# A change to a kernel

A Trainium2 kernel in Tile. Each change is traced through the code before it is run; then its result is given, and at the end why.

## The inputs

From the reference program:

~~~python
D_MODEL = 1024
BATCH = 1
SEQ = 256
DEPTH = 2
N_MIXERS = 2
N_A = (DEPTH + 1) // 2
N_B = DEPTH // 2
D_FF = 2816
LRU_WIDTH = D_MODEL
LRU_HEADS = 16
LRU_HEAD_DIM = LRU_WIDTH // LRU_HEADS
LRU_C = 8.0
CONV_WIDTH = 4
SG_WIDTH = D_MODEL
SG_HEADS = 8
SG_HEAD_DIM = SG_WIDTH // SG_HEADS
CHUNK = 128
NORM_EPS = 1e-6
N_META = 16
ATT_HEAD_DIM = 64
ATT_HEADS = D_MODEL // ATT_HEAD_DIM
ATT_KV_HEADS = ATT_HEADS // 8
ATT_WIDTH = ATT_HEADS * ATT_HEAD_DIM
ATT_KV_WIDTH = ATT_KV_HEADS * ATT_HEAD_DIM
WINDOW = 128
ATT_BLOCK = 128
ROT_DIM = ATT_HEAD_DIM // 4
ROPE_THETA = 500000.0
M_HEADS = 4
M_V_DIM = D_MODEL // M_HEADS
M_QK_DIM = M_V_DIM // 2
M_WIDTH = M_HEADS * M_V_DIM
M_QK_WIDTH = M_HEADS * M_QK_DIM
CHUNK_2 = 64
CONV_K = 4
MIX_WIDTH = ATT_WIDTH + M_WIDTH
SPLIT_SIZES = (ATT_WIDTH, ATT_KV_WIDTH, ATT_KV_WIDTH, ATT_WIDTH,
               M_QK_WIDTH, M_QK_WIDTH, M_WIDTH, M_HEADS, M_HEADS, M_WIDTH, M_WIDTH)
IN_WIDTH = sum(SPLIT_SIZES)
EPS = 1e-6
def setup_inputs(seed=0):
    out = dict(first_inputs(seed))
    for name, value in second_inputs(seed + 1).items():
        if name != "x":
            out[name + "_2"] = value
    return out
def setup_inputs(seed=0):
    import zlib
    import numpy as np
    out = dict(_drawn_inputs(seed))
    spreads = {}
    factors = {'rec_gate_a_b': 8.0,
     'rec_gate_x_b': 8.0,
     'sg_v_norm': 3.509,
     'norm_g_2': 8.0,
     'attn_q_norm_g_2': 8.0,
     'attn_k_norm_g_2': 8.0,
     'attn_sink_2': 8.0,
     'mlstm_conv_b_2': 46.096,
     'mlstm_b_i_2': 64.0,
     'mlstm_out_norm_g_2': 8.0}
    for name, (base, spread) in spreads.items():
        noise = np.random.default_rng([zlib.crc32(name.encode()), seed]).standard_normal(out[name].shape)
        drawn = base * np.exp(spread * noise) if base else spread * noise
        out[name] = __import__('jax').numpy.asarray(drawn.astype(out[name].dtype))
    for name, factor in factors.items():
        out[name] = (out[name] * factor).astype(out[name].dtype)
    return out
~~~

## The kernel

This version passes the check below. Parts that the changes do not touch are left out, as marked.

~~~python
import math
from contextlib import ExitStack
import numpy as np
import concourse.bass as bass
import concourse.tile as tile
from concourse import mybir
F32 = mybir.dt.float32
F32R = mybir.dt.float32r
AF = mybir.ActivationFunctionType
ALU = mybir.AluOpType
PSUM = bass.MemoryType.PSUM
P = 128
D = 1024
ND = 8
SEQ = 256
NMETA = 16
L2 = NMETA + SEQ
DFF = 2816
NF = DFF // P
EPS = 1e-6
NEG = -1e30
OFF_AQ, OFF_AK, OFF_AV, OFF_AG = 0, 1024, 1152, 1280
OFF_MQ, OFF_MK, OFF_MV = 2304, 2816, 3328
OFF_MI, OFF_MF, OFF_MO, OFF_MG = 4352, 4356, 4360, 5384
def _head_pair(i, base):
    return ((base + 64 * i, 64, 0), (base + 64 * (i + 8), 64, 64))
def _straight(start):
    return ((start, P, 0),)
def _plan_in(n):
    head = [(j, k) for j in range(2) for k in range(6)] + [(j, k) for j in range(2) for k in (6, 7)]
    return head + [(j, k) for j in range(2, n) for k in range(8)]
def _plan_out(nk, together, first):
    head = [(j, k) for j in range(together) for k in range(first)]
    head += [(j, k) for j in range(together) for k in range(first, nk)]
    return head + [(j, k) for j in range(together, ND) for k in range(nk)]
_REC_ORDER = [(1, 0), (1, 1)]
for _i in range(6):
    _REC_ORDER += [(0, _i), (1, _i + 2)]
_REC_ORDER += [(0, 6), (0, 7)]
_SG_ORDER = [(1, _i) for _i in range(8)] + [(0, _i) for _i in range(8)]
_FFN_ORDER = [(_g, _f) for _f in range(NF) for _g in range(2)]
# ... lines 42 to 44 left out
for _i in range(8):
    _ORDER_2 += [("mo", _i), ("mg", _i)]
_ORDER_2 += [("ag", _i) for _i in range(8)]
_BASE_2 = {"ak": OFF_AK, "av": OFF_AV, "mq": OFF_MQ, "mk": OFF_MK, "mv": OFF_MV, "mo": OFF_MO, "mg": OFF_MG}
_FFN_IN, _MIX_IN, _IN_2 = (_plan_in(len(o)) for o in (_FFN_ORDER, _SG_ORDER, _ORDER_2))
_FFN_OUT, _MIX_OUT, _OUT_2 = _plan_out(NF, 0, 0), _plan_out(8, 6, 4), _plan_out(16, 4, 8)
def _cols_2(kind, i):
    if kind == "mi":
        return ((OFF_MI, 4, 0), (OFF_MF, 4, 32))
    if kind in ("aq", "ag"):
        return _head_pair(i, OFF_AQ if kind == "aq" else OFF_AG)
    return ((_BASE_2[kind] + P * i, P, 0),)
def _phases():
    out = []
    def add(name, layer, plan, rows, cols):
        out.append((name, layer, [(rows(k), cols(j)) for j, k in plan]))
    tile_ = lambda i: _straight(P * i)
    def ffn(name, l):
        add(name + "_w_in", l, _FFN_IN, tile_, lambda j: _straight(DFF * _FFN_ORDER[j][0] + P * _FFN_ORDER[j][1]))
        add(name + "_w_out", l, _FFN_OUT, tile_, tile_)
    for l in range(2):
        ffn("ffn1", l)
        name, order = (("rec", _REC_ORDER), ("sg", _SG_ORDER))[l]
        add(name + "_w_in", 0, _MIX_IN, tile_, lambda j, order=order: _straight(D * order[j][0] + P * order[j][1]))
        add(name + "_w_out", 0, _MIX_OUT, tile_, tile_)
        ffn("ffn2", l)
    for l in range(2):
        add("w_in_2", l, _IN_2, tile_, lambda j: _cols_2(*_ORDER_2[j]))
        add("w_out_2", l, _OUT_2, lambda k: _straight(D + P * k) if k < 8 else _head_pair(k - 8, 0), tile_)
    return out
def _stream_units():
    units = []
    for name, layer, blocks in _phases():
        units += [(name, layer, blocks[b : b + 8]) for b in range(0, len(blocks), 8)]
    return units
def _n_k(unit):
    return len(unit[2])
def _chunks(units):
    sizes, out, u = [1, 1, 1, 1], [], 0
    while u < len(units):
        n = sizes.pop() if sizes else 2
        out.append(list(range(u, min(u + n, len(units)))))
        u += n
    return out
def _pack_unit(inputs, unit):
    name, layer, blocks = unit
    w = inputs[name][layer]
    out = np.zeros((P, len(blocks), P), np.float32)
    for k, (rows, cols) in enumerate(blocks):
        for r0, rn, rd in rows:
            for c0, cn, cd in cols:
                out[rd : rd + rn, k, cd : cd + cn] = w[r0 : r0 + rn, c0 : c0 + cn]
    return out
def _pack_gates(x):
    out = np.zeros((P, 16, P), np.float32)
    for g, name in enumerate(("rec_gate_a_w", "rec_gate_x_w")):
        for i in range(8):
            for j in range(2):
                out[64 * j : 64 * j + 64, 8 * g + i, 64 * j : 64 * j + 64] = x[name][0][2 * i + j]
    return out.reshape(P, 16 * P)
def _pack_stream(inputs):
    units = _stream_units()
    parts = []
    for chunk in _chunks(units):
        blocks = [_pack_unit(inputs, units[u]).reshape(P, -1) for u in chunk]
        parts.append(np.concatenate(blocks, axis=1).reshape(-1))
    return np.concatenate(parts)
_PAR = [
    ("ffn1_norm", 16), ("mix_norm", 16), ("ffn2_norm", 16), ("final_norm", 8), ("norm_g_2", 16),
    ("conv_w", 32), ("conv_b", 8), ("gate_a_b", 8), ("gate_x_b", 8), ("lambda", 8), ("v_norm", 8),
    ("q_g", 2), ("k_g", 2), ("mconv_w", 64), ("mconv_b", 16), ("b_if", 2), ("out_g", 16),
    ("sink", 32), ("sink3", 4),
# ... lines 117 to 121 left out
_PAR_W = _o
def _cols(a):
    return np.ascontiguousarray(np.asarray(a).reshape(-1, P).T)
def _pack_params(x):
    v = {}
    for n in ("ffn1_norm", "mix_norm", "ffn2_norm", "final_norm", "norm_g_2"):
        v[n] = _cols(x[n])
    v["conv_w"] = _cols(x["rec_conv_w"])
    v["conv_b"] = _cols(x["rec_conv_b"])
    v["gate_a_b"] = _cols(x["rec_gate_a_b"])
    v["gate_x_b"] = _cols(x["rec_gate_x_b"])
    v["lambda"] = _cols(x["rec_lambda"])
    v["v_norm"] = _cols(x["sg_v_norm"])
    v["q_g"] = np.concatenate([x["attn_q_norm_g_2"].T] * 2, axis=0)
    v["k_g"] = np.concatenate([x["attn_k_norm_g_2"].T] * 2, axis=0)
    v["mconv_w"] = _cols(x["mlstm_conv_w_2"])
    v["mconv_b"] = _cols(x["mlstm_conv_b_2"])
    b_if = np.zeros((P, 2), np.float32)
    b_if[0:4] = x["mlstm_b_i_2"].T
    b_if[32:36] = x["mlstm_b_f_2"].T
    v["b_if"] = b_if
    v["out_g"] = _cols(x["mlstm_out_norm_g_2"])
    s = x["attn_sink_2"]
    by_pair = s.reshape(2, 2, 8).transpose(0, 2, 1).reshape(1, 32)
    v["sink"] = np.broadcast_to(by_pair, (P, 32))
    v["sink3"] = np.concatenate([np.repeat(s[l].reshape(2, 8).T, 16, axis=0) for l in range(2)], axis=1)
    return np.ascontiguousarray(np.concatenate([v[n] for n, _ in _PAR], axis=1))
_CONST = [
    ("ident", P), ("half", 2 * P), ("bo2", 2), ("m1", 128), ("m2", 256), ("m3", L2), ("cos", L2), ("sin", L2),
# ... lines 151 to 156 left out
_CONST_W = _o
def _pack_constants():
    v = {"ident": np.eye(P)}
    half = np.arange(P) // 64
    v["half"] = np.broadcast_to(np.concatenate([half == 0, half == 1])[None, :], (P, 2 * P))
    v["bo2"] = half[:, None] == np.arange(2)[None, :]
    def mask(tq, nk):
        k = np.arange(nk)[None, :]
        t = tq[:, None]
        seen = ((k < NMETA) & (k <= t)) | ((k >= NMETA) & (k <= t) & (t - k < 128))
        return np.where(seen, 0.0, NEG)
    v["m1"] = mask(np.arange(128), 128)
    v["m2"] = mask(128 + np.arange(128), 256)
    v["m3"] = mask(256 + np.arange(128) % 16, L2)
    inv = np.float32(500000.0) ** (-np.arange(0, 16, 2, dtype=np.float32) / np.float32(16))
    ang = (np.arange(L2, dtype=np.float32)[:, None] * inv.astype(np.float32)[None, :]).astype(np.float64)
    c, s = np.cos(ang).T, np.sin(ang).T
    cos, sin = np.ones((P, L2)), np.zeros((P, L2))
    for b in (0, 64):
        cos[b : b + 8], cos[b + 8 : b + 16] = c, c
        sin[b : b + 8], sin[b + 8 : b + 16] = -s, s
    v["cos"], v["sin"] = cos, sin
    sel = np.zeros((P, 4 * P))
    for h in range(4):
        sel[h, h * P : (h + 1) * P] = 1.0
    v["sel"] = sel
    v["sel3"] = np.arange(P)[:, None] - 112 == np.arange(P)[None, :] % 16
    return np.ascontiguousarray(np.concatenate([np.asarray(v[n], np.float32) for n, _ in _CONST], axis=1))
HOP = 0.15
SETS = {AF.Silu: "silu", AF.Gelu_apprx_tanh: "gelu", AF.Exp: "exp", AF.Sqrt: "sqrt", AF.Ln: "ln"}
class _Event:
    def __init__(self, n=1):
        self.n, self.t, self.value = n, 0.0, None
    def set(self, now, value=None):
        self.n -= 1
        self.t = max(self.t, now)
        if value is not None:
            self.value = value
    @property
    def done(self):
        return self.n <= 0
class _Task:
    def __init__(self, gen, prio, ready):
        self.gen, self.prio, self.ready, self.desc = gen, prio, ready, None
class _Issue:
    AHEAD = 1.0
    MARGIN = 0.5
    SWITCH = 1.28
    patience = 0.0
    KEEP = 3
    def __init__(self):
        self.clk = dict.fromkeys("TAVP", 0.0)
        self.tasks, self.now, self.set = [], 0.0, None
        self.free = {"ps": 8, "e": 8, "ee": 2, "att": 3, "m": 2}
        self.mm = 0
    def spawn(self, gen, prio=5):
        t = _Task(gen, prio, self.now)
        t.desc = next(gen, None)
        if t.desc is not None:
            self.tasks.append(t)
    def give(self, name, n=1):
        if name in ("mm", "aux"):
            self.mm -= n if name == "mm" else 0
            name = "ps"
        self.free[name] += n
    def can_take(self, name, n):
        if name == "aux":
            return self.free["ps"] - n >= max(0, self.KEEP - self.mm)
        return self.free[name] >= n
    def option(self, t):
        d = t.desc
        while isinstance(d, _Event):
            if not d.done:
                return None
            t.ready = max(t.ready, d.t)
            self.now = t.ready
            d = t.desc = t.gen.send(None)
        if callable(d[0]):
# ... lines 235 to 238 left out
            d = t.desc = d[1:]
        need = d[2] if len(d) > 2 else {}
        if not all(self.can_take(k, n) for k, n in need.items()):
            return None
        best = None
        for e in d[0]:
            cost = d[1][e] if isinstance(d[1], dict) else d[1]
            s = max(self.clk[e], t.ready + HOP)
            fn = d[3] if len(d) > 3 else None
            if e == "T":
                s = max(self.clk[e], t.ready + self.MARGIN)
            if e == "A" and fn is not None and SETS.get(fn) not in (None, self.set):
                if self.limit - t.ready < self.patience:
                    continue
# ... lines 253 to 255 left out
        if best is None:
            return None
        p = t.prio() if callable(t.prio) else t.prio
        return (*best, p)
    def issue(self, t, e, end):
        d = t.desc
        for k, n in (d[2] if len(d) > 2 else {}).items():
            self.free["ps" if k == "aux" else k] -= n
        if e == "A" and len(d) > 3 and SETS.get(d[3]) is not None:
            self.set = SETS[d[3]]
        self.clk[e] = end
        t.ready = self.now = end
        try:
            t.desc = t.gen.send(e)
        except StopIteration:
            self.tasks.remove(t)
    def step(self, limit):
        best, self.limit = {}, limit
        for t in list(self.tasks):
# ... lines 275 to 280 left out
                continue
            e, s, end, p = o
            if e == "T" and s > max(self.clk["T"], limit - self.AHEAD):
                continue
            late = max(0.0, s - self.clk[e] - 0.15)
            key = (late, p, end)
            if e not in best or key < best[e][0]:
                best[e] = (key, s, end, t)
        for e in sorted(best, key=lambda e: best[e][1]):
            key, s, end, t = best[e]
            if s <= limit:
                self.issue(t, e, end)
                return True
        return False
    def run(self):
        while self.step(self.clk["T"] + self.AHEAD):
            pass
    def until(self, done):
        limit = self.clk["T"] + self.AHEAD
        while not done():
            if not self.step(limit):
                limit += 0.2
                if limit > self.clk["T"] + 500.0:
                    raise RuntimeError([(t.gen.__qualname__, t.desc) for t in self.tasks])
def _a(n, aps=0):
    return 0.1 + 0.000833 * n + 0.093 * aps
def _v(n):
    return 0.07 + 0.00104 * n
def _v2(n):
    return 0.07 + 0.00052 * n
class _Kernel(_Issue):
    RING = 6
    RAW = 3
    T_BUFS = 76
    def __init__(self, tc, es, stream, xT, metaT, par, const, wsT, gates, bs, out):
        super().__init__()
        self.tc, self.nc = tc, tc.nc
        self.out_d, self.stream = out, stream
        self.sb = es.enter_context(tc.tile_pool(name="sb", bufs=1))
        self.ps = es.enter_context(tc.tile_pool(name="ps", bufs=1, space=PSUM))
        self.n = 0
        self.units = _stream_units()
        self.chunks = _chunks(self.units)
        self.next_unit = self.next_hi = self.next_lo = self.next_chunk = 0
        self.left = []
        self.raw, self.w, self.stream_off, self.dma = {}, {}, 0, 0.0
        self.used, self.hi_ready, self.lo_ready = {}, {}, {}
        self.xT_d, self.metaT_d, self.par_d, self.const_d, self.wsT_d, self.gates_d, self.bs_d = xT, metaT, par, const, wsT, gates, bs
    def name(self, s):
        self.n += 1
        return f"{s}{self.n}"
    def t(self, w=L2, dt=F32, rows=P):
        return self.sb.tile([rows, w], dt, tag="t", bufs=self.T_BUFS, name=self.name("t"))
    def e(self, w, rows=P):
        return self.sb.tile([rows, w], F32, tag="e", bufs=8, name=self.name("e"))
    def small(self, w, tag="s", bufs=40):
        return self.sb.tile([P, w], F32, tag=tag, bufs=bufs, name=self.name("s"))
    def wide(self, dt=F32, rows=P):
        return self.sb.tile([rows, D], dt, tag="wide", bufs=4, name=self.name("wide"))
    def aux(self):
        return self.ps.tile([P, 512], F32, tag="ps", bufs=8, name=self.name("aux"))
    def p(self, name, j=0, n=1):
        o, _ = _PAR_OFF[name]
        return self.par[:, o + j : o + j + n]
    def c(self, name):
        o, w = _CONST_OFF[name]
        return self.const[:, o : o + w]
    def can_load(self):
        c = self.next_chunk
        return c < len(self.chunks) and (c < self.RAW or self.chunks[c - self.RAW][-1] < self.next_lo)
    def load_chunk(self):
        ids = self.chunks[self.next_chunk]
        self.next_chunk += 1
        w = sum(_n_k(self.units[u]) * P for u in ids)
        raw = self.sb.tile([P, 2 * D], F32, tag="raw", bufs=self.RAW, name=self.name("raw"))
        src = self.stream[self.stream_off : self.stream_off + P * w].rearrange("(p w) -> p w", p=P)
        self.nc.sync.dma_start(raw[:, :w], src)
        self.stream_off += P * w
        self.dma = max(self.dma, self.now) + P * w * 4 / 350e3
        o = 0
        for u in ids:
            n = _n_k(self.units[u]) * P
            self.raw[u] = (raw[:, o : o + n], self.dma + 2.0)
            o += n
    def urgency(self, u):
        return 0 if u - self.next_unit < 2 else 3 if u - self.next_unit < 4 else 8
    def hi_parts(self):
        for u in range(len(self.units)):
            def ready(u=u):
                if u not in self.raw or (u >= self.RING and u - self.RING not in self.used):
                    return None
                return max(self.raw[u][1], self.used.get(u - self.RING, 0.0))
            n = _n_k(self.units[u]) * P
            yield (ready, "A", _a(n))
            src = self.raw[u][0]
            hi = self.sb.tile([P, D], F32R, tag="wh", bufs=self.RING, name=self.name("wh"))
            lo = self.sb.tile([P, D], F32R, tag="wl", bufs=self.RING, name=self.name("wl"))
            self.nc.scalar.activation(hi[:, :n], src, AF.Copy)
            self.w[u] = (hi, lo, src)
            self.hi_ready[u] = self.now
            self.next_hi = u + 1
    def lo_parts(self):
        for u in range(len(self.units)):
            n = _n_k(self.units[u]) * P
            yield (lambda u=u: self.hi_ready.get(u), "V", _v(n))
            hi, lo, src = self.w[u]
            self.nc.vector.tensor_tensor(lo[:, :n], src, hi[:, :n].bitcast(F32), ALU.subtract)
            self.lo_ready[u] = self.now
            self.raw.pop(u)
            self.next_lo = u + 1
            while self.can_load():
                self.load_chunk()
    def start_weights(self):
        for _ in range(self.RAW):
            self.load_chunk()
        self.spawn(self.hi_parts(), lambda: self.urgency(self.next_hi))
        self.spawn(self.lo_parts(), lambda: self.urgency(self.next_lo))
    def next_block(self):
        u, left = self.next_unit, self.left
        if not left:
            self.until(lambda: u in self.lo_ready)
            self.clk["T"] = max(self.clk["T"], self.lo_ready[u])
            self.left = left = list(range(_n_k(self.units[u])))
        i = left.pop(0)
        s = slice(i * P, i * P + P)
        hi, lo, _ = self.w[u]
        if not left:
            self.w.pop(u)
            self.next_unit += 1
        return hi[:, s], lo[:, s], None if left else u
    def mm3(self, out, wh, wl, xh, xl, start, stop):
        mm = self.nc.tensor.matmul
        mm(out, lhsT=wh, rhs=xh, start=start, stop=False)
        mm(out, lhsT=wl, rhs=xh, start=False, stop=False)
        mm(out, lhsT=wh, rhs=xl, start=False, stop=stop)
    def products(self, plan, rhs, evict, spans=None, prio=2):
        count, banks = {}, {}
        for j, _ in plan:
            count[j] = count.get(j, 0) + 1
        for b, (j, k) in enumerate(plan):
            start = j not in banks
            if start:
                self.until(lambda: self.free["ps"] > 0)
                self.free["ps"] -= 1
                self.mm += 1
                banks[j] = self.ps.tile([P, 512], F32, tag="ps", bufs=8, name=self.name("mm"))
            count[j] -= 1
            self.until(lambda: rhs[k].done)
            wh, wl, u = self.next_block()
            xh, xl = rhs[k].value
            c0 = spans(j) if spans else 0
            n = xh.shape[1] - c0
            o = banks[j][:, :n]
            self.clk["T"] = max(self.clk["T"], rhs[k].t) + 3 * (0.0025 + n / 2400)
            self.mm3(o, wh, wl, xh[:, c0:], xl[:, c0:], start, count[j] == 0)
            if u is not None:
                self.used[u] = self.clk["T"]
            if count[j] == 0:
                self.now = self.clk["T"] + 0.2
                self.spawn(evict(j)(o), prio)
            if b % 2:
                self.run()
        self.run()
    def split(self, src, ev, n):
        hi, lo = self.t(n, F32R), self.t(n, F32R)
        e = yield ("A", _a(n))
        self.nc.scalar.activation(hi, src, AF.Copy)
        yield ("V", _v(n))
        self.nc.vector.tensor_tensor(lo, src, hi.bitcast(F32), ALU.subtract)
        ev.set(self.now, (hi, lo))
    def copy(self, out, src, n):
        e = yield ("AV", {"A": _a(n), "V": _v(n)})
        if e == "A":
            self.nc.scalar.copy(out, src)
        else:
            self.nc.vector.tensor_copy(out, src)
    def feed(self, src, g, ev, n):
        hi, lo = self.t(n, F32R), self.t(n, F32R)
        yield ("A", _a(n, 1))
        self.nc.scalar.activation(hi, src, AF.Copy, scale=g)
        yield ("V", _v(n) + 0.06)
        self.nc.vector.scalar_tensor_tensor(lo, src, g, hi.bitcast(F32), ALU.mult, ALU.subtract)
        ev.set(self.now, (hi, lo))
    def add_square(self, acc, src, d, n):
        tile_, first, all_ = acc
        if d == 0:
            yield ("A", _a(n))
            self.nc.scalar.activation(tile_, src, AF.Square)
            first.set(self.now)
        else:
            sq = self.t(n)
            yield ("A", _a(n))
            self.nc.scalar.activation(sq, src, AF.Square)
            yield first
            yield ("V", _v(n))
            self.nc.vector.tensor_tensor(tile_, tile_, sq, ALU.add)
        all_.set(self.now)
    def new_acc(self, n):
        return self.t(n), _Event(), _Event(ND)
    def events(self, n=ND):
        return [_Event() for _ in range(n)]
    def blocks(self, n):
        return (0, P) if n == SEQ else (0, P, L2 - P)
    def token_sums(self, ps, src, n, rhs):
        w = rhs.shape[1]
        for j, s in enumerate(self.blocks(n)):
            self.nc.tensor.matmul(ps[:, w * j : w * j + w], lhsT=src[:, s : s + P], rhs=rhs, start=True, stop=True)
    def power(self, x, n):
        yield ("P", 0.3 + 0.166 * n)
        self.nc.gpsimd.tensor_tensor(x, x, self.mhalf[:, :n], ALU.pow)
    def diagonal(self, dg, st, step, n):
        ident = self.c("ident")
        yield ("V", _v2(P) * 2 + (0.08 if n > SEQ else 0.0))
        for j, s in enumerate(self.blocks(n)):
            if j < 2:
                o, i = dg[:, s : s + P], ident
            else:
                o, i = dg[:, 2 * P : n], ident[:, 112:P]
            self.nc.vector.tensor_scalar(o, i, st[:, step * j : step * j + 1], None, ALU.mult)
    def spread(self, st, n, out):
        dg = self.t(n)
        yield from self.diagonal(dg, st, 1, n)
        yield ("T", 0.46, {"aux": 1})
        ps = self.aux()
        self.nc.tensor.matmul(ps[:, :n], lhsT=self.ones, rhs=dg, start=True, stop=True)
        yield from self.copy(out, ps[:, :n], n)
        self.give("aux")
    def norm(self, acc, n, ev):
        nb = len(self.blocks(n))
        yield acc[2]
        yield ("T", 0.22 * nb, {"aux": 1})
        ps = self.aux()
        self.token_sums(ps, acc[0], n, self.ones[:, 0:1])
        st = self.small(nb)
        yield ("V", 0.1)
        self.nc.vector.tensor_scalar(st, ps[:, :nb], 1.0 / D, EPS, ALU.mult, ALU.add)
        self.give("aux")
        yield from self.power(st, nb)
        rb = self.t(n)
        yield from self.spread(st, n, rb)
        ev.set(self.now, (rb, st))
    def ffn(self, h, x, rb_ev, n, out_evict):
        nc = self.nc
        hid, sig = self.events(NF), self.events(NF)
        def gate(f):
            def run(o):
                yield rb_ev
                g, s = self.t(n), self.t(n)
                yield ("V", _v(n))
                nc.vector.tensor_tensor(g, o, rb_ev.value[0], ALU.mult)
                self.give("mm")
                yield ("A", _a(n), {}, AF.Silu)
                nc.scalar.activation(s, g, AF.Silu)
                sig[f].set(self.now, s)
            return run
        def up(f):
            def run(o):
                v = self.t(n)
                yield sig[f]
                yield ("V", _v(n))
                nc.vector.tensor_tensor(v, o, sig[f].value, ALU.mult)
                self.give("mm")
                yield from self.split(v, hid[f], n)
            return run
        self.products(_FFN_IN, x, lambda j: (gate, up)[_FFN_ORDER[j][0]](_FFN_ORDER[j][1]))
        def out(d):
            def run(o):
                y = self.t(n)
                yield ("V", _v(n))
                nc.vector.scalar_tensor_tensor(y, o, 0.5, rb_ev.value[0], ALU.mult, ALU.mult)
                self.give("mm")
                yield ("V", _v(n))
                nc.vector.tensor_tensor(h[d], h[d], y, ALU.add)
                yield from out_evict(d)
            return run
        self.products(_FFN_OUT, hid, out, prio=1)
    def next_feed(self, h, gname, goff, n):
        x, acc, rb = self.events(), self.new_acc(n), _Event()
        def ev(d):
            yield from self.feed(h[d], self.p(gname, goff + d), x[d], n)
            yield from self.add_square(acc, h[d], d, n)
            if d == ND - 1:
                self.spawn(self.norm(acc, n, rb), 1)
        return x, rb, ev
    def mixer_out(self, h, rhs, out_evict):
        def out(d):
            def run(o):
                yield ("V", _v(SEQ))
                self.nc.vector.tensor_tensor(h[d], h[d], o, ALU.add)
                self.give("mm")
                yield from out_evict(d)
            return run
        self.products(_MIX_OUT, rhs, out, prio=1)
    def conv4(self, v, xp, n, w, off, step, b):
        nc = self.nc
        yield ("A", _a(n, 2))
        nc.scalar.activation(v, xp[:, 0:n], AF.Identity, scale=self.p(w, off), bias=b)
        for k in range(1, 4):
            yield ("V", _v(n) + 0.06)
            nc.vector.scalar_tensor_tensor(v, xp[:, k : k + n], self.p(w, off + step * k), v, ALU.mult, ALU.add)
    def gelu_evict(self, rb_ev, n, then):
        def run(o):
            v, y = self.t(n), self.t(n)
            yield rb_ev
            yield ("V", _v(n))
            self.nc.vector.tensor_tensor(v, o, rb_ev.value[0], ALU.mult)
            self.give("mm")
            yield ("A", _a(n), {}, AF.Gelu_apprx_tanh)
            self.nc.scalar.activation(y, v, AF.Gelu_apprx_tanh)
            yield from then(y)
        return run
    def rec_mixer(self, h, x, rb_ev, out_evict):
        nc, n = self.nc, SEQ
        gates = [self.wide(), self.wide()]
        for g in range(2):
            nc.sync.dma_start(gates[g], self.gates_d[:, g * D : g * D + D])
        hs, yh = self.events(), self.events()
        def r_evict(i):
            def run(o):
                xp, v = self.t(n + 4), self.t(n)
                nc.gpsimd.memset(xp[:, 0:3], 0.0)
                yield rb_ev
                yield ("V", _v(n))
# ... lines 604 to 638 left out
            return run
        group = [_Event(4), _Event(4)]
        def product(k):
            def run(y):
                yield hs[k]
                yield ("V", _v(n))
                nc.vector.tensor_tensor(y, y, hs[k].value, ALU.mult)
                yield from self.split(y, yh[k], n)
            return run
        self.patience = 8.0
        self.products(_MIX_IN, x, lambda j: (
            r_evict(_REC_ORDER[j][1]) if _REC_ORDER[j][0] else self.gelu_evict(rb_ev, n, product(_REC_ORDER[j][1]))
        ))
        self.until(lambda: yh[0].done)
        self.patience = 0.0
        self.mixer_out(h, yh, out_evict)
    def sg_mixer(self, h, x, rb_ev, out_evict):
        nc, n = self.nc, SEQ
        acc, rv_ev = self.new_acc(n), _Event()
        sgp, ug = self.events(), self.events()
        wsT, bs = self.wide(), self.wide()
        nc.gpsimd.dma_start(wsT, self.wsT_d)
        nc.gpsimd.dma_start(bs, self.bs_d)
        for i in range(8):
            s = wsT[:, i * P : i * P + P]
            nc.gpsimd.affine_select(s, s, [[1, P]], ALU.is_ge, 0.0, base=0, channel_multiplier=-1)
        self.spawn(self.norm(acc, n, rv_ev), 1)
        def head(i):
            def run(v):
                yield from self.add_square(acc, v, i, n)
                yield rv_ev
                yield ("V", _v(n) + 0.06)
                nc.vector.scalar_tensor_tensor(v, v, self.p("v_norm", i), rv_ev.value[0], ALU.mult, ALU.mult)
                yield ("T", 0.22, {"aux": 1})
                ps = self.aux()
                for c in range(2):
                    nc.tensor.transpose(ps[:, c * P : c * P + P], v[:, c * P : c * P + P], self.c("ident"))
                vt = self.t(n)
                yield from self.copy(vt, ps[:, :n], n)
                self.give("aux")
                yield ("T", 0.44, {"aux": 1})
                ps = self.aux()
                s = slice(i * P, i * P + P)
                for c in range(2):
                    o = ps[:, c * P : c * P + P]
                    nc.tensor.matmul(o, lhsT=vt[:, c * P : c * P + P], rhs=wsT[:, s], start=True, stop=True)
                sg = self.t(n)
                yield ("V", _v(n))
                nc.vector.tensor_tensor(
                    sg.rearrange("p (c q) -> p c q", c=2), ps[:, :n].rearrange("p (c q) -> p c q", c=2),
                    bs[:, s].unsqueeze(1).to_broadcast([P, 2, P]), ALU.add,
                )
                self.give("aux")
                sgp[i].set(self.now, sg)
            return run
        def product(k):
            def run(y):
                yield sgp[k]
                yield ("V", _v(n))
                nc.vector.tensor_tensor(y, y, sgp[k].value, ALU.mult)
                yield from self.split(y, ug[k], n)
            return run
        self.products(_MIX_IN, x, lambda j: self.gelu_evict(rb_ev, n, (product, head)[_SG_ORDER[j][0]](_SG_ORDER[j][1])))
        self.mixer_out(h, ug, out_evict)
    def setup(self):
        nc, sb = self.nc, self.sb
        self.par = sb.tile([P, _PAR_W], F32, name="par")
        nc.scalar.dma_start(self.par, self.par_d)
        h = []
        for d in range(ND):
            t = self.t(SEQ)
            nc.scalar.dma_start(t, self.xT_d[d * P : d * P + P, :])
            h.append(t)
        self.now = 3.0
        self.start_weights()
        self.ones = sb.tile([P, P], F32, name="ones")
        nc.vector.memset(self.ones, 1.0)
        self.mhalf = sb.tile([P, 40], F32, name="mhalf")
        nc.gpsimd.memset(self.mhalf, -0.5)
        self.const = sb.tile([P, _CONST_W], F32, name="const")
        nc.scalar.dma_start(self.const, self.const_d)
        x, rb, ev = self.next_feed(h, "ffn1_norm", 0, SEQ)
        for d in range(ND):
            self.now = 5.0 + 0.4 * d
            self.spawn(ev(d), 1)
        self.spawn(self.parameters(), 9)
        return h, x, rb
    def parameters(self):
        nc = self.nc
        self.hb = self.sb.tile([P, 16], F32, name="hb")
        self.g4 = self.sb.tile([P, 16], F32, name="g4")
        self.nsink = self.sb.tile([P, 36], F32, name="nsink")
        self.sp2 = self.sb.tile([P, 8], F32, name="sp2")
        self.sp4 = self.sb.tile([P, 8], F32, name="sp4")
        self.sel = self.sb.tile([4, 4 * P], F32R, name="sel")
        lam = self.p("lambda", 0, 8)
        n, y, s, s2, r = (self.small(8) for _ in range(5))
        yield ("V", 0.4)
        nc.vector.tensor_copy(self.sel, self.c("sel")[:4])
        nc.vector.tensor_scalar(self.hb, self.p("gate_a_b", 0, 16), 0.5, None, ALU.mult)
        nc.vector.tensor_scalar(self.g4, self.p("out_g", 0, 16), 0.25, None, ALU.mult)
        nc.vector.tensor_scalar(self.nsink, self.p("sink", 0, 36), -1.0, None, ALU.mult)
        nc.vector.scalar_tensor_tensor(n, lam, -1.0, lam, ALU.mult, ALU.min)
        yield ("A", 0.2, {}, AF.Exp)
        nc.scalar.activation(y, n, AF.Exp)
        yield ("V", 2.0)
        nc.vector.tensor_scalar(s, y, 2.0, None, ALU.add)
        nc.vector.reciprocal(s, s)
        nc.vector.tensor_tensor(s, s, y, ALU.mult)
        nc.vector.tensor_tensor(s2, s, s, ALU.mult)
        nc.vector.tensor_scalar(r, s2, 1.0 / 15, 1.0 / 13, ALU.mult, ALU.add)
        for k in (11, 9, 7, 5, 3, 1):
            nc.vector.tensor_tensor(r, r, s2, ALU.mult)
            nc.vector.tensor_scalar(r, r, 1.0 / k, None, ALU.add)
        nc.vector.tensor_tensor(r, r, s, ALU.mult)
        nc.vector.tensor_scalar(n, lam, -1.0, 0.0, ALU.mult, ALU.max)
        nc.vector.scalar_tensor_tensor(self.sp2, r, 2.0, n, ALU.mult, ALU.add)
        nc.vector.tensor_scalar(self.sp4, self.sp2, -4.0, None, ALU.mult)
        nc.vector.tensor_scalar(self.sp2, self.sp2, -2.0, None, ALU.mult)
    def rope(self, out, src, n=L2):
        nc = self.nc
        sh, a = self.t(n), self.t(n)
        swap = [i + 8 if i < 8 else i - 8 if i < 16 else i for i in range(32)]
        yield ("V", _v(n))
        nc.vector.stream_shuffle(sh, src, swap)
        yield ("V", _v(n))
        nc.vector.tensor_tensor(a, src, self.c("cos"), ALU.mult)
        yield ("V", _v(n))
        nc.vector.tensor_tensor(sh, sh, self.c("sin"), ALU.mult)
        yield ("V", _v(n))
        nc.vector.tensor_tensor(out, a, sh, ALU.add)
    def softmax(self, scores, blocks, scale_cols, nsink, sink):
        nc = self.nc
        nh, nb = len(scores), len(blocks)
        w = blocks[-1][0] + blocks[-1][1]
        pt = [self.e(w) for _ in scores]
        mx, nm, es, dn = (self.small(nh * nb) for _ in range(4))
        for j in range(nh):
            for b, (a, bw, mask) in enumerate(blocks):
                yield ("V", _v(bw) + 0.06)
                nc.vector.tensor_tensor_reduce(
                    out=pt[j][:, a : a + bw], in0=scores[j][:, a : a + bw], in1=mask, scale=scale_cols[j][b], scalar=-3e38,
                    op0=ALU.add, op1=ALU.max, accum_out=mx[:, b * nh + j : b * nh + j + 1],
                )
            self.give("aux")
        yield ("V", 0.07 * 2 * nb)
        for b in range(nb):
            s = slice(b * nh, b * nh + nh)
            nc.vector.scalar_tensor_tensor(nm[:, s], mx[:, s], -1.0, nsink, ALU.mult, ALU.min)
            nc.vector.tensor_tensor(es[:, s], nm[:, s], sink, ALU.add)
        for j in range(nh):
            for b, (a, bw, _) in enumerate(blocks):
                k = b * nh + j
                yield ("A", _a(bw, 2), {}, AF.Exp)
# ... lines 793 to 800 left out
        for j in range(nh):
            for b, (a, bw, _) in enumerate(blocks):
                k = b * nh + j
                yield ("V", _v2(bw) + 0.06)
                nc.vector.tensor_scalar(pt[j][:, a : a + bw], pt[j][:, a : a + bw], dn[:, k : k + 1], None, ALU.mult)
        return pt
    def hybrid(self, l, h, x, rb_ev, out_evict):
        nc, n = self.nc, L2
        last = l == 1
        c0 = NMETA if last else 0
        no = n - c0
        ident = self.c("ident")
        k_ev, v_ev, m_ev, c_ev, rho_ev = (_Event() for _ in range(5))
        q_ev, q3_ev, sq3_ev, mv_ev = self.events(), _Event(8), _Event(8), [_Event(2) for _ in range(4)]
        st_ev = _Event(9)
        mqk = {(i, j): _Event() for i in range(4) for j in range(2)}
        to, gg = self.events(), self.events()
        att_ev = [_Event(2) for _ in range(8)]
        y_ev = self.events(16)
        q3, sq3 = self.t(P), self.t(P)
        self.until(lambda: self.can_take("aux", 1))
        self.free["ps"] -= 1
        stat = self.ps.tile([P, 512], F32, tag="ps", bufs=8, name=self.name("stat"))
        mva, mvb, mvc = self.wide(), self.wide(), self.wide(rows=NMETA)
        att = {}
        def att_tile(i):
            if i not in att:
                att[i] = self.t(n)
            return att[i]
        parts3 = ((0, P), (1, P), (2, NMETA))
        def gates_evict(o):
# ... lines 832 to 866 left out
            for k, w in parts3:
                nc.tensor.transpose(ps[:w, 4 * k : 4 * k + 4], c[:4, k * P : k * P + w], ident[:4, :4])
            for k, s in enumerate(self.blocks(n)):
                nc.tensor.transpose(ps[:, 16 + 4 * k : 20 + 4 * k], mm[:4, s : s + P], ident[:4, :4])
            cc = self.sb.tile([P, 12], F32, tag="cc", bufs=1, name=self.name("cc"))
            em = self.sb.tile([P, 12], F32, tag="em", bufs=1, name=self.name("em"))
# ... lines 873 to 910 left out
        def transposed(vz, ps):
            for k, w in parts3:
                nc.tensor.transpose(ps[:w, k * P : k * P + P], vz[:, k * P : k * P + w], ident)
# ... lines 914 to 952 left out
        def q_scales():
# ... lines 954 to 961 left out
            rho = self.sb.tile([P, 34], F32, tag="rho", bufs=1, name=self.name("rho"))
# ... lines 963 to 1071 left out
        def mqk_evict(i, is_k):
            ch = 4 * is_k + i
            def run(o):
                xp = self.sb.tile([P, n + 4], F32, tag="xp", bufs=3, name=self.name("xp"))
# ... lines 1076 to 1105 left out
        def mlstm(hd):
# ... lines 1107 to 1118 left out
            ee = self.sb.tile([P, mb[2][0] + P], F32, tag="ee", bufs=2, name=self.name("ee"))
# ... lines 1120 to 1146 left out
            for b, t0 in enumerate(self.blocks(n)):
                terms = [(a, w, s0, k0) for a, s0, w, k0 in mb if s0 <= t0 + P - 1 and k0 <= t0]
                for q, (a, w, s0, k0) in enumerate(terms):
                    nc.tensor.matmul(
                        out[2][:, b : b + 1], lhsT=ee[:w, a + t0 - k0 : a + t0 - k0 + P], rhs=self.ones[:w, 0:1],
                        start=q == 0, stop=q == len(terms) - 1,
                    )
            self.give("ee")
# ... lines 1155 to 1176 left out
            ps = self.aux()
            self.token_sums(ps, sq[0], n, self.ones[:, 0:1])
            yield ("V", 0.2)
            nc.vector.scalar_tensor_tensor(r2, ps[:, 0:3], 1.0 / 256, r2, ALU.mult, ALU.mult)
# ... lines 1181 to 1188 left out
            ps = self.aux()
            nc.tensor.matmul(ps[:, :n], lhsT=self.ones, rhs=dg, start=True, stop=True)
            for j in range(2):
                yield ("V", _v(no))
# ... lines 1193 to 1195 left out
            for j in range(2):
                self.spawn(m_out(2 * hd + j, ng[j][:, c0:]), 2)
        def m_out(k, v):
            yield gg[k]
            yield ("V", _v(no))
            nc.vector.tensor_tensor(v, v, gg[k].value, ALU.mult)
            yield from self.split(v, y_ev[k], no)
        def mo_evict(i):
            def run(o):
                v, t = self.t(no), self.t(no)
                yield ("V", _v(no))
                nc.vector.tensor_tensor(v, o, rb_ev.value[0][:, c0:], ALU.mult)
                self.give("mm")
                yield ("A", _a(no))
                nc.scalar.activation(t, v, AF.Tanh, scale=0.5)
                to[i].set(self.now, t)
            return run
# ... lines 1213 to 1227 left out
        def ag_evict(i):
# ... lines 1229 to 1241 left out
            return run
        self.spawn(q_scales(), 2)
        self.spawn(att_tail(), 4)
        for i in range(8):
            self.spawn(att_pair(i), 4)
        for hd in range(4):
            self.spawn(mlstm(hd), 3)
        evicts = {
            "aq": q_evict, "ak": lambda i: k_evict, "av": lambda i: v_evict, "mi": lambda i: gates_evict, "mv": mv_evict,
            "mq": lambda i: mqk_evict(i, 0), "mk": lambda i: mqk_evict(i, 1), "mo": mo_evict, "mg": mg_evict, "ag": ag_evict,
        }
        self.products(
            _IN_2, x, lambda j: evicts[_ORDER_2[j][0]](_ORDER_2[j][1]),
            lambda j: c0 if _ORDER_2[j][0] in ("mo", "mg", "ag") else 0,
        )
        self.products(_OUT_2, y_ev, lambda d: lambda o: out_evict(d, o), prio=1)
    def run_all(self):
        nc = self.nc
        h, x, rb = self.setup()
        for l in range(2):
            x2, rb2, ev = self.next_feed(h, "mix_norm", 8 * l, SEQ)
            self.ffn(h, x, rb, SEQ, ev)
            x, rb, ev = self.next_feed(h, "ffn2_norm", 8 * l, SEQ)
            (self.rec_mixer, self.sg_mixer)[l](h, x2, rb2, ev)
            if l == 0:
                x2, rb2, ev = self.next_feed(h, "ffn1_norm", 8, SEQ)
                self.ffn(h, x, rb, SEQ, ev)
                x, rb = x2, rb2
        x2, acc1, acc2, rb2, r1_ev = self.events(), self.new_acc(L2), self.new_acc(L2), _Event(), _Event()
        hg = [self.t(L2) for _ in range(ND)]
        R1 = self.sb.tile([P, L2], F32, name="R1")
        for d in range(ND):
            nc.sync.dma_start(hg[d][:, :NMETA], self.metaT_d[d * P : d * P + P, :])
        nc.gpsimd.memset(acc1[0][:, :NMETA], D * (1.0 - EPS) / P)
        def ev(d):
            yield ("A", _a(SEQ, 1))
            nc.scalar.activation(hg[d][:, NMETA:], h[d], AF.Copy, scale=self.p("final_norm", d))
            yield from self.feed(hg[d], self.p("norm_g_2", d), x2[d], L2)
            yield from self.add_square((acc1[0][:, NMETA:], *acc1[1:]), h[d], d, SEQ)
            yield from self.add_square(acc2, hg[d], d, L2)
            if d == ND - 1:
                self.spawn(factors(), 1)
        def factors():
            yield acc1[2]
            yield acc2[2]
            yield ("T", 1.3, {"aux": 1})
            ps = self.aux()
            self.token_sums(ps[:, 0:3], acc1[0], L2, self.ones[:, 0:1])
            self.token_sums(ps[:, 4:7], acc2[0], L2, self.ones[:, 0:1])
            s1, s2 = self.small(3), self.small(3)
            yield ("V", 0.1)
# ... lines 1293 to 1300 left out
            yield ("V", 0.07)
            nc.vector.tensor_tensor(s2, s2, s1, ALU.mult)
            r = self.t(L2)
            yield from self.spread(s2, L2, r)
            rb2.set(self.now, (r, s2))
            yield from self.spread(s1, L2, R1)
            r1_ev.set(self.now)
        self.ffn(h, x, rb, SEQ, ev)
        x3, rb3, ev3 = self.next_feed(hg, "norm_g_2", 8, L2)
        def out_evict(d, o):
            t = hg[d]
            yield r1_ev
            yield ("V", _v(L2))
            nc.vector.tensor_tensor(t, t, R1, ALU.mult)
            yield ("V", _v(L2))
            nc.vector.tensor_tensor(t, t, o, ALU.add)
            self.give("mm")
            yield from ev3(d)
        self.hybrid(0, hg, x2, rb2, out_evict)
        def last_evict(d, o):
            y = self.t(SEQ)
            yield ("V", _v(SEQ))
            nc.vector.tensor_tensor(y, hg[d][:, NMETA:], o, ALU.add)
            self.give("mm")
            nc.sync.dma_start(self.out_d[d * P : d * P + P, :], y)
        self.hybrid(1, hg, x3, rb3, last_evict)
        self.until(lambda: not self.tasks)
def kernel(**inputs):
    import concourse.bacc as bacc
    from concourse.bass_utils import run_bass_kernel_spmd
    x = {k: np.asarray(v) for k, v in inputs.items()}
    arrays = {
        "stream": _pack_stream(x),
        "xT": np.ascontiguousarray(x["x"][0].T),
        "metaT": np.ascontiguousarray(x["meta_2"].T),
        "par": _pack_params(x),
        "const": _pack_constants(),
        "wsT": np.ascontiguousarray(x["sg_w_s"][0].transpose(2, 0, 1)).reshape(P, 8 * P),
        "gates": _pack_gates(x),
        "bs": np.ascontiguousarray(np.broadcast_to(x["sg_b_s"][0].reshape(1, 8 * P), (P, 8 * P))),
    }
    nc = bacc.Bacc("TRN2", target_bir_lowering=False, num_devices=1)
    args = [nc.dram_tensor(n, a.shape, mybir.dt.from_np(a.dtype), kind="ExternalInput").ap() for n, a in arrays.items()]
    args.append(nc.dram_tensor("outT", (D, SEQ), F32, kind="ExternalOutput").ap())
    with tile.TileContext(nc) as tc:
        with ExitStack() as es:
            k = _Kernel(tc, es, *args)
            with tc.manual_schedule():
                k.run_all()
    r = run_bass_kernel_spmd(nc, [arrays], core_ids=[0])
    return np.ascontiguousarray(np.asarray(r.results[0]["outT"]).T)[None]
~~~

## The check

Each version is built for the chip and then run in the instruction-level simulator with its race detector on. The run must end, and the outputs must be finite and agree with the reference within bounds. A version can fail by a data race, a semaphore race, a deadlock, NaN or inf, wrong values, a read of memory that it has not written, or a refusal by the build. The simulator fills memory that was never written with NaN and refuses most reads of bytes that still belong to an earlier tile. Tile gives a tile its slot at its first write; tiles of one tag take their slots in the order in which the code first writes them, while other ready work may be reordered; a deadlock over slots is found when the kernel is built.

## Change 1, to the kernel above

~~~diff
--- before.py
+++ after.py
@@ -311,7 +311,7 @@
 class _Kernel(_Issue):
     RING = 6
     RAW = 3
-    T_BUFS = 76
+    T_BUFS = 60
     def __init__(self, tc, es, stream, xT, metaT, par, const, wsT, gates, bs, out):
         super().__init__()
         self.tc, self.nc = tc, tc.nc
~~~

### Trace

1. The diff has one hunk. `T_BUFS = 76` becomes `T_BUFS = 60`. It touches only `t()`, which passes `bufs=self.T_BUFS` for tag `"t"` in SBUF. PSUM banks, semaphores named in code, shapes and indices keep their values.

2. Who uses the tag: `t()` serves `h` (8 tiles in `setup`), each `feed` and `split` (a hi and a lo), `new_acc`, `rb = self.t(n)` in `norm`, `dg` in `spread`, and the temporaries `g`, `s`, `v`, `y`, `sq`. The default width `L2` is 272 fp32, or 1088 bytes, so space falls by about 16 slots. The build has no new space problem.

3. Does Python's issue model know the slot count? `self.free = {"ps": 8, "e": 8, "ee": 2, "att": 3, "m": 2}` has no `"t"` entry. The printed `need` checks therefore never hold back a `t` tile, and the issue order is unaffected by the constant. Only Tile's slot allocation sees 60.

4. What does the first FFN hold as input? `h` is 8 tiles, `x` is 8 hi/lo pairs, or 16, and `rb` is 1: 25 long-lived tiles. The accumulator of the first norm dies after its `token_sums`. The `x` tiles stay needed through the final j of `_FFN_IN`, since `_plan_in(44)` reads all 8 k for each j.

5. What does it produce? `up(f)` ends in `yield from self.split(v, hid[f], n)`, two tiles for each of NF = 22, so 44 in all. In `_FFN_IN`, after f = 0 the total is 27; after f = 10 it is 47; after f = 16 it is 25 + 34 = 59, before temporaries. By f = 17 it is 61 unless `x` tiles have gone, and they go only at j = 43. Could the PSUM banks let the PE run on to j = 43 here? Some lag between matmul and evict is possible, so this point is suspicious but depends on the issue order. The next phase decides more firmly.

6. `_FFN_OUT = _plan_out(NF, 0, 0)` is j = 0..7, each with k = 0..21. Every j reads all `hid[k].value`, so no `hid` pair can be released before its matmul in j = 7. Through j = 0..6 the live set is 44 `hid` + 8 `h` + 1 `rb` (read by each `out(d)`) = 53.

7. The evictions add to it. `out(d)` writes `y`, adds into `h[d]`, then `out_evict(d)` from `next_feed` runs `feed` (two tiles kept in `x[d]` for the mixer that follows this FFN) and `add_square` (one accumulator, plus a temporary `sq` for d > 0).
   - d = 0: 53 + 2 + 1 = 56 after `y` dies.
   - d = 1: 58 kept, with `y` or `sq` briefly 59.
   - d = 2: 60 kept; its `sq` is a 61st.
   - d = 6: 53 + 14 + 1 = 68 kept, about 70 with temporaries.
   The old 76 covers 70; 60 does not. The mixer reads `x2` only after the FFN, so those pairs cannot leave.

8. Can the write that lacks a slot be overtaken by what frees one? A slot returns only after j = 7 begins reading `hid`. The stalled write sits on ScalarE (`Square` into `sq`, or `hi` of a feed) or VectorE (`y`). The kernel is traced under `with tc.manual_schedule():`, so each of those engines issues its instructions in the order written.

9. Does the PE reach j = 7 without those queues? Its weights come from `nc.scalar.activation(hi[:, :n], src, AF.Copy)` and the VectorE subtract, in a ring of `RING = 6` units, at most 48 blocks ahead. From the end of j = 2, five groups of 22, or 110 blocks, remain, and 88 precede the first block of j = 7. The weight copies lie behind the stalled write. So the PE starves before j = 7. d = 3 to 6 need still more slots.

10. Could the scheduler release `hid` early? Its release depends on all accessors, j = 7's matmuls included, so no.

11. The last FFN is tighter: `hg` is first written by the `metaT` DMAs before `self.ffn`, adding 8, and it has two accumulators. It would fail too, but later. Lines left out in `step`, `option` and the mixers do not enter this count.

12. Forecast: the first `_FFN_OUT` needs about 70 live `t` tiles against 60 slots, with the freeing matmuls behind the waiting writes. It is a cycle over slots, found at the build. Bytes are never overwritten, since the slot wait protects them, so no wrong value precedes it.

Verdict before the run: it deadlocks (chance of passing: 3 in 100).

### Result

The version deadlocked.

~~~text
DeadlockException: Deadlock detected!
Tile t270_1451 (needed by I-1463, InstActivation from kernel.py::533) is waiting for a slot of tag 't' of pool 'sb' (bufs=60); all of that tag's slots are held by t110_527, t111_528, t121_578, t122_579, t133_648, t134_649, t13_94, t145_718, t146_719, t14_95, t157_788, t158_789, t15_96, t169_858, t16_97, t170_859, t17_98, t181_928, t182_929, t18_99, t193_998, t194_999, t19_100, t1_65, t205_1068, t206_1069, t20_101, t217_1138, t218_1139, t21_102, t229_1208, t22_103, t230_1209, t23_104, t241_1278, t242_1279, t24_105, t253_1348, t254_1349, t25_106, t265_1418, t266_1419, t269_1450, t26_107, t27_108 [cut]
Tile raw280_1499 (needed by I-1500, InstDMACopy from kernel.py::357) is waiting for a slot of tag 'raw' of pool 'sb' (bufs=3); all of that tag's slots are held by raw244_1289, raw256_1359, raw268_1429.
If the tiles on a line above must be live at the same time, raise bufs= for their tag or give some of them another tag.
  line 1345, in kernel: with tile.TileContext(nc) as tc:
~~~

## Why change 1 failed

Another version passed the same check. Against the failing version (the hunks that bear on the fault; 6 others are left out):

~~~diff
--- before.py
+++ after.py
@@ -311,7 +315,7 @@
 class _Kernel(_Issue):
     RING = 6
     RAW = 3
-    T_BUFS = 60
+    T_BUFS = 76
     def __init__(self, tc, es, stream, xT, metaT, par, const, wsT, gates, bs, out):
         super().__init__()
         self.tc, self.nc = tc, tc.nc
~~~

`T_BUFS = 60` leaves too few slots while `_FFN_IN` of the first FFN runs. Eight `h` tiles (`t1_65` is printed), sixteen `x` tiles (`t13_94` to `t27_108` are printed) and one `rb` make 25. Every completed `split(v, hid[f], n)` keeps two more until `_FFN_OUT`. The last pair listed, `t265_1418` and `t266_1419`, fits f = 16 likely: 17 pairs are 34, so 59. `t269_1450` is then `g` of the next gate, the 60th. `t270_1451` is its `s`, the 61st, first written by `nc.scalar.activation(s, g, AF.Silu)`; the listing is cut, so the exact f is an inference from these counts.

`hid` is read only in `_FFN_OUT`, and every `x` pair is read up to j = 43 of `_FFN_IN`. The PE needs further weights to get there, and their `hi` copies also run on ScalarE, which under `with tc.manual_schedule():` issues its instructions in the order written. In this kernel `tc.manual_schedule()` makes each engine issue its instructions in the order written, so copies written after the Silu cannot start, and the wait closes on itself. The stuck `raw280_1499`, behind three held `raw` tiles, agrees with stalled weight readers, likely.

`T_BUFS = 76` cures it: 25 + 44 = 69 leaves seven slots for temporaries, and the passing result confirms it. The deciding rule is the message's: no free slot of tag `t`.

On a chip. The build stops while the instructions are being ordered, so no program exists and nothing reaches a chip.

The trace in hindsight. The outcome and mechanism were right, but the place was wrong. Step 5 came closest: its 59 after f = 16 and "By f = 17 it is 61" fit the held list as far as it is printed, though the 61st tile was `s`, wanted before the pair of f = 17; yet it ended undecided on whether the PE runs on to j = 43. The result settles that it did not.
Step 8 is false in "The stalled write sits on ScalarE (`Square` into `sq`, or `hi` of a feed) or VectorE (`y`)": the stuck write is the Silu into `s`. Its "A slot returns only after j = 7 begins reading `hid`" does not hold for that write either: the `x` tiles would have come back first, after j = 43 of `_FFN_IN`.
Step 12 names the wrong phase in "the first `_FFN_OUT` needs about 70 live": the build stopped in `_FFN_IN`, where the 61st tile was wanted. The later counts of steps 7, 9 and 11 were not run at 60. No verdict rested on left-out lines.

To carry over. When a shared tag's `bufs` is lowered, count its live tiles phase by phase, and settle the first phase that exceeds the limit before moving on. Check whether the accesses that free those tiles need work queued behind the waiting write.
